# A change to a kernel

A Trainium2 kernel in Tile for eight cores. Each change is traced through the code before it is run; then its result is given, and at the end why.

## The inputs

From the reference program:

~~~python
D_MODEL = 1024
BATCH = 1
SEQ = 512
DEPTH = 1
ATTN_HEADS = 8
HEAD_DIM = 64
ATTN_WIDTH = ATTN_HEADS * HEAD_DIM
IDX_HEADS = 8
IDX_DIM = 64
TOPK_MAX = 256
Q_BLOCK = 128
POOL_WINDOWS = (2, 4, 8, 16)
POOL_GROUPS = len(POOL_WINDOWS)
POOL_WIDTH = D_MODEL - ATTN_WIDTH
POOL_GROUP_DIM = POOL_WIDTH // POOL_GROUPS
REL_BUCKETS = 32
REL_MAX_DIST = 128
N_GROUPS = 4
EXPERTS_PER_GROUP = 8
N_EXPERTS = N_GROUPS * EXPERTS_PER_GROUP
TOP_K_INNER = 2
D_EXPERT = 256
LN_EPS = 1e-5
DEEPNORM_ALPHA = (2 * DEPTH) ** 0.25
DEEPNORM_BETA = (8 * DEPTH) ** -0.25
Q_OFF = 0
K_OFF = Q_OFF + ATTN_WIDTH
V_OFF = K_OFF + ATTN_WIDTH
IQ_OFF = V_OFF + ATTN_WIDTH
IK_OFF = IQ_OFF + IDX_HEADS * IDX_DIM
IW_OFF = IK_OFF + IDX_DIM
P_OFF = IW_OFF + IDX_HEADS
IN_WIDTH = P_OFF + POOL_WIDTH
kernel_name = 'hybrid_dsa_pool_hmoe_deepnorm'
_drawn_inputs = setup_float32
def setup_float32(seed: int = 0) -> dict:
    key = jax.random.key(0)
    ks = jax.random.split(key, 17)
    nrm = lambda k, shape, s: jax.random.normal(k, shape, jnp.float32) * s
    col_scale = jnp.ones((IN_WIDTH,), jnp.float32).at[V_OFF:IQ_OFF].set(DEEPNORM_BETA)
    return {
        'x': nrm(ks[0], (BATCH, SEQ, D_MODEL), 1.0),
        'w_in': nrm(ks[1], (DEPTH, D_MODEL, IN_WIDTH), D_MODEL ** -0.5) * col_scale,
        'w_pool': nrm(ks[2], (DEPTH, POOL_GROUPS, POOL_GROUP_DIM, POOL_GROUP_DIM), POOL_GROUP_DIM ** -0.5),
        'pool_scale': 1.0 + nrm(ks[3], (DEPTH, POOL_WIDTH), 0.05),
        'w_out': nrm(ks[4], (DEPTH, D_MODEL, D_MODEL), D_MODEL ** -0.5) * DEEPNORM_BETA,
        'rel_bias': nrm(ks[5], (REL_BUCKETS, ATTN_HEADS), 0.5),
        'ln1_g': 1.0 + nrm(ks[6], (DEPTH, D_MODEL), 0.05),
        'ln1_b': nrm(ks[7], (DEPTH, D_MODEL), 0.02),
        'w_r1': nrm(ks[8], (DEPTH, D_MODEL, N_GROUPS), D_MODEL ** -0.5),
        'b_r1': nrm(ks[9], (DEPTH, N_GROUPS), 0.01),
        'w_r2': nrm(ks[10], (DEPTH, D_MODEL, N_EXPERTS), D_MODEL ** -0.5),
        'b_r2': nrm(ks[11], (DEPTH, N_EXPERTS), 0.01),
        'w_gate': nrm(ks[12], (DEPTH, N_EXPERTS, D_MODEL, D_EXPERT), D_MODEL ** -0.5),
        'w_up': nrm(ks[13], (DEPTH, N_EXPERTS, D_MODEL, D_EXPERT), D_MODEL ** -0.5),
        'w_down': nrm(ks[14], (DEPTH, N_EXPERTS, D_EXPERT, D_MODEL), D_EXPERT ** -0.5) * DEEPNORM_BETA,
        'ln2_g': 1.0 + nrm(ks[15], (DEPTH, D_MODEL), 0.05),
        'ln2_b': nrm(ks[16], (DEPTH, D_MODEL), 0.02),
    }
def setup_float32(seed=0):
    import zlib
    import numpy as np
    out = dict(_drawn_inputs(seed))
    spreads = {}
    factors = {'pool_scale': 3.225, 'rel_bias': 2.778, 'b_r1': 29.891, 'b_r2': 8.0, 'ln2_b': 2.861}
    for name, (base, spread) in spreads.items():
        noise = np.random.default_rng([zlib.crc32(name.encode()), seed]).standard_normal(out[name].shape)
        drawn = base * np.exp(spread * noise) if base else spread * noise
        out[name] = __import__('jax').numpy.asarray(drawn.astype(out[name].dtype))
    for name, factor in factors.items():
        out[name] = (out[name] * factor).astype(out[name].dtype)
    return out
def setup_inputs():
    return {k: jnp.asarray(v).astype(jnp.bfloat16) for k, v in setup_float32(0).items()}
~~~

## The kernel

This version passes the check below. Parts that the changes do not touch are left out, as marked.

~~~python
import math
from statistics import NormalDist
import ml_dtypes
import numpy as np
import concourse.bass as bass
from concourse import mybir
from concourse.libnrt import PhysicalAddress, get_dma_mask_from_physical, logical_to_physical_core_id
F = mybir.ActivationFunctionType
A = mybir.AluOpType
X = mybir.AxisListType.X
BF = mybir.dt.bfloat16
F32 = mybir.dt.float32
U32 = mybir.dt.uint32
I32 = mybir.dt.int32
ENG = mybir.EngineType
NEG = -1.0e30
LOW = -(2.0 ** 127)
ALPHA = 2.0 ** 0.25
EPS = 1e-5
GROUP = [list(range(8))]
CAP = 64
NIT = 4
def input_shard_spec():
    c = ("core_a", "core_b", "hbm")
    return {
        "x": (None, c, None),
        "w_gate": (None, c, None, None),
        "w_up": (None, c, None, None),
        "w_down": (None, c, None, None),
    }
def _rel_bucket(n):
    n = np.maximum(n, 0)
    nf = np.maximum(n, 1).astype(np.float32)
    large = 16 + (np.log(nf / np.float32(16)) / np.float32(math.log(8.0)) * np.float32(16)).astype(np.int32)
    large = np.minimum(large, 31)
    return np.where(n < 16, n, large)
def _consts():
    bf = ml_dtypes.bfloat16
    ident = np.eye(128, dtype=np.float32)
# ... lines 40 to 47 left out
    quad = np.tile(np.eye(32, dtype=np.float32), (4, 4)) / 1024.0
# ... lines 49 to 89 left out
def kernel(tc, ins, outs):
    nc = tc.nc
    PE, V, S, G = nc.tensor, nc.vector, nc.scalar, nc.gpsimd
# ... lines 93 to 98 left out
    tab_d = nc.dram_tensor("tab_scratch", [8, 1024], BF)
# ... lines 100 to 104 left out
        engines={ENG.PE, ENG.Activation, ENG.DVE, ENG.SP}
    ):
        def sb(name, shape, dt=BF, tag=None):
            return sp.tile(shape, dt, name=name, tag=tag or name)
        def ps(shape, dt=F32, tag="b"):
            return pp.tile(shape, dt, name="bank", tag=tag, bufs={"b": 3, "L": 4, "w": 1}[tag])
# ... lines 111 to 113 left out
        def warm(n, w=256):
            for _ in range(n * 512 // w):
                PE.matmul(p_warm[:, 0:w], lhsT=wz[:, 0:128], rhs=wz[:, 0:w], start=True, stop=True)
        def fill(n):
            for _ in range(n):
                PE.matmul(p_warm[:, 0:128], lhsT=wz[:, 0:128], rhs=wz[:, 0:128], start=True, stop=True)
# ... lines 120 to 122 left out
        ident = idd[:, 0:128]
# ... lines 124 to 148 left out
        wgu = sb("wgu", [128, 4, 2, 8, 256])
        wd = sb("wd", [128, 4, 2, 1024])
        loads = []
        def load(o, i, depth=3):
            d = nc.sync.dma_start(out=o, in_=i, allow_slow_non_contiguous=True)
            if len(loads) >= depth:
                tc.add_manual_dep(
                    d.ins, loads[-depth].ins.name,
                    mybir.DependencyInfo(mybir.DependencyClass.Sync, mybir.DependencyReason.DATA),
                    reason="bounded queue depth",
                )
            loads.append(d)
            return d
        def gated(d, gate):
            tc.add_manual_dep(
                d.ins, gate.ins.name,
                mybir.DependencyInfo(mybir.DependencyClass.Sync, mybir.DependencyReason.DATA),
                reason="exchange first",
            )
        V.memset(rbx[:], NEG)
        nc.sync.dma_start(out=xin[:], in_=xs_in[:, :])
        S.dma_start(out=idd[:], in_=id_d[:, :])
# ... lines 171 to 175 left out
        S.dma_start(out=row[:], in_=row_d[bass.ds(S.partition_id(), 1), :, :].rearrange("o p f -> (o p) f"))
# ... lines 177 to 217 left out
        S.dma_start(out=ohc[:], in_=oh_d[:, :])
        S.dma_start(out=rbx[0:32, :], in_=ins["rel_bias"][:, :])
# ... lines 220 to 234 left out
        ) as cc:
# ... lines 236 to 251 left out
            def iq_mm(h, p_iq, k0, k1):
                for k in range(k0, k1):
                    for j in (2 * h, 2 * h + 1):
                        PE.matmul(p_iq[:, j - 2 * h, :], lhsT=w_iq[:, k, j * 128:(j + 1) * 128], rhs=xd[:, k, 0, :], start=(k == 0 and j == 2 * h), stop=(k == 7), skip_group_check=True)
            def iq_copy(h, p_iq):
                jj = slice(2 * h, 2 * h + 2)
                V.tensor_copy(iqblk[0:64, jj, 0:64], p_iq[0:64])
                return V.tensor_copy(iqblk[64:128, jj, 64:128], p_iq[64:128])
            p_iq = [ps([128, 2, 64], tag="L") for _ in range(2)]
# ... lines 261 to 272 left out
            fill(4)
            cc.wait_inc(s_ik, i1, acquire=[ikA[:]])
            relu = sb("relu", [128, 4, 512])
            def dots(j):
                p_d = ps([128, 512], tag="L")
                PE.matmul(p_d[:], lhsT=iqblk[:, j, :], rhs=ikA[:], start=True, stop=True)
                return p_d
# ... lines 280 to 305 left out
            G.tensor_tensor(sig[:], mv[:, 1:2], halfc[:], op=A.pow)
            V.scalar_tensor_tensor(t[:], mv[:, 0:1], row[:, 0:1], row[:, 2:3], op0=A.mult, op1=A.add)
            cc.wait_inc(s_x, i2, acquire=[xA[:]])
            tok4 = (pidP % 2) * 256
            win0 = (pidP // 4 + (pidP + 2) // 8) * 128
            PE.matmul(p_s[:], lhsT=ident, rhs=caus[:], start=False, stop=True, skip_group_check=True)
            xb = sb("xb", [128, 512])
            S.activation(xb[:], p_s[:], F.Copy)
            p_k = ps([128, 256], tag="L")
            for k in range(8):
                PE.matmul(p_k[:], lhsT=wk[:, k, :], rhs=xA[:, k, bass.ds(tok4, 256)], start=(k == 0), stop=(k == 7))
            S.activation(ks[:], p_k[:], F.Copy)
            i3 = cc.remote_dma_broadcast_einops(kA[:], ks[:], remote_sem=s_k, repeat="R p f -> S p R f")
            off = 448 - pid * 64 + (pid // 4 + (pid + 2) // 8) * 128
            def toep(head0, nh, step):
                base = tab_d[head0:head0 + 1, bass.ds(off, 256)]
                return bass.AP(tensor=base.tensor, offset=base.offset, ap=[[1, 64], [step * 1024, nh], [1, 256]])
            wo_k = [4, 5, 6, 7, 0, 1, 2, 3]
            def wo_load(n, depth=3):
                for _ in range(n):
                    k = wo_k.pop(0)
                    load(w_o[:, k, :], wout[:, k, :], depth)
# ... lines 328 to 335 left out
            p_q = ps([64, 512], tag="L")
            for k in range(8):
                PE.matmul(p_q[:], lhsT=wq[:, k, :], rhs=xA[:, k, :], start=(k == 0), stop=(k == 7))
            S.activation(qs[:], p_q[:], F.Copy, scale=0.125)
            i3q = cc.remote_dma_broadcast_einops(qA[:], qs[:], remote_sem=s_q, rearrange="R p (S f) -> S p R f")
            p_vu = ps([128, 4, 128])
            for tt in range(4):
                for k in range(8):
                    PE.matmul(p_vu[:, tt, :], lhsT=xA[:, k, tt * 128:(tt + 1) * 128], rhs=wvu[:, k, :, :].rearrange("p a f -> p (a f)"), start=(k == 0), stop=(k == 7))
            vs_done = S.activation(vs[:], p_vu[:, :, 0:64], F.Copy)
            S.activation(us[:], p_vu[:, :, 64:128], F.Copy)
            warm(3)
            i4 = cc.remote_dma_broadcast_einops(vA[:], vs[:].rearrange("p t f -> p (t f)"), remote_sem=s_v, repeat="R p f -> S p R f")
            def gated_wo(n, gate):
                n0 = len(loads)
                wo_load(n)
                gated(loads[n0], gate)
            junk = sb("junk", [128, 512])
            cnt = sb("cnt", [128, NIT + 1], F32)
            tm = sb("tm", [128, 1], F32)
            V.scalar_tensor_tensor(t[:], sig[:], row[:, 1:2], t[:], op0=A.mult, op1=A.add)
            V.tensor_scalar(dn[:], row[:, 4:4 + NIT], sig[:], None, op0=A.mult)
            for n in range(NIT):
                c = cnt[:, n:n + 1]
                V.tensor_scalar(junk[:], xb[:], t[:], 0.0, op0=A.is_ge, op1=A.add, accum_out=c)
                V.scalar_tensor_tensor(tm[:], dn[:, n:n + 1], -121.0, t[:], op0=A.mult, op1=A.add)
                V.scalar_tensor_tensor(t[:], c, dn[:, n:n + 1], tm[:], op0=A.mult, op1=A.add)
            ind = sb("ind", [128, 512], F32)
            m = sb("m", [128, 1], F32)
# ... lines 365 to 370 left out
            bad = sb("bad", [128, 2], F32)
            V.tensor_scalar(ind[:], p_s[:], t[:], 0.0, op0=A.is_ge, op1=A.add, accum_out=c)
            V.scalar_tensor_tensor(y[:], ind[:], LOW, p_s[:], op0=A.mult, op1=A.add)
            V.tensor_tensor(m[:], row[:, 3:4], c, op=A.subtract)
            V.max(v8[:, 0:8], y[:])
            V.tensor_scalar(pen[:], row[:, 10:26], m[:], LOW, op0=A.is_ge, op1=A.mult)
            V.tensor_scalar(bad[:, 0:1], m[:], 16.5, None, op0=A.is_gt)
            V.scalar_tensor_tensor(v8b[:, 0:8], v8[:, 0:8], LOW / 2, pen[:, 0:8], op0=A.max, op1=A.add)
            V.scalar_tensor_tensor(bad[:, 1:2], m[:], -0.5, bad[:, 0:1], op0=A.is_lt, op1=A.add)
            p_fl = ps([1, 1])
            PE.matmul(p_fl[:], lhsT=bad[:, 1:2], rhs=onec[:], start=True, stop=True)
            fl = sb("fl", [1, 1], I32)
            S.activation(fl[:], p_fl[:], F.Copy)
            p_pl = ps([64, 4, 128])
            for o in range(4):
                PE.matmul(p_pl[:, o, :], lhsT=us[:, o, :], rhs=band[:, 0 if o == 0 else 1, :], start=True, stop=(o == 0))
                if o:
                    PE.matmul(p_pl[:, o, :], lhsT=us[:, o - 1, :], rhs=band[:, 2, :], start=False, stop=True)
            cc.wait_inc(s_q, i3q, acquire=[qA[:]])
            for a in range(2):
                pr = slice(a * 64, a * 64 + 64)
                S.activation(qblk[pr, :, a * 64:a * 64 + 64], qA[:].rearrange("p (j a) f -> p a j f", a=2)[:, a], F.Copy)
            V.match_replace(ind[:], v8b[:, 0:8], y[:], LOW)
            V.max(v8[:, 8:16], ind[:])
            V.scalar_tensor_tensor(v8b[:, 8:16], v8[:, 8:16], LOW / 2, pen[:, 8:16], op0=A.max, op1=A.add)
            V.match_replace(y[:], v8b[:, 8:16], ind[:], LOW)
            fv = nc.values_load(fl[0:1, 0:1], engines=(ENG.DVE,), min_val=0, max_val=128)
            V.tensor_scalar(mb[:], y[:], -1.0e38, NEG, op0=A.is_gt, op1=A.mult)
            p_sc = ps([128, 4])
            for g in range(4):
                PE.matmul(p_sc[:, g:g + 1], lhsT=psrow[0:1, g * 128:(g + 1) * 128], rhs=ones[0:1, 0:1], start=True, stop=True)
            pls_done = S.activation(pls[:], p_pl[:].rearrange("p a b -> p (a b)"), F.Copy)
            i5 = cc.remote_dma_broadcast_einops(plA[:], pls[:], remote_sem=s_pl, rearrange="R p (S f) -> S p R f")
            G.iota(cf[:, 0:64], [[1, CAP]], base=-4096, channel_multiplier=0, allow_small_or_imprecise_dtypes=True)
            G.iota(cf[:, 64:72], [[CAP, 8]], base=CAP, channel_multiplier=0, allow_small_or_imprecise_dtypes=True)
            S.activation(pscale[:], p_sc[:], F.Copy)
            oA = sb("oA", [128, 2, 8, 256])
            gated(G.memset(oA[:], 0.0), pls_done)
            def small(o, i):
                nc.sync.dma_start(out=o, in_=i, allow_slow_non_contiguous=True)
            def spread(j, n):
                base = ins[n][0:1, :]
                small(gq[:, j, :], bass.AP(tensor=base.tensor, offset=base.offset, ap=[[256, 4], [0, 32], [1, 256]]))
# ... lines 414 to 422 left out
            for e in range(4):
                for m, n in ((0, "w_gate"), (1, "w_up")):
                    src = ins[n][0][e].rearrange("(k p) n -> p k n", p=128)
                    for h in range(2):
                        moe_loads.append((wgu[:, e, m, 4 * h:4 * h + 4], src[:, 4 * h:4 * h + 4]))
            for h in range(2):
                for e in range(4):
                    src = ins["w_down"][0][e].rearrange("(k p) n -> p k n", p=128)
                    moe_loads.append((wd[:, e, :, h * 512:(h + 1) * 512], src[:, :, h * 512:(h + 1) * 512]))
            def moe_load(n, gate=None):
                for _ in range(n):
                    d = load(*moe_loads.pop(0), depth=4)
                    if gate is not None:
                        gated(d, gate)
            moe_load(1)
# ... lines 438 to 443 left out
            p_l = [ps([128, 512], tag="L") for _ in range(4)]
            warm(4)
            cc.wait_inc(s_k, i3, acquire=[kA[:]])
            for j in range(4):
                PE.matmul(p_l[j][:], lhsT=qblk[:, j, :], rhs=kA[:, 2 * j:2 * j + 2, :].rearrange("p t f -> p (t f)"), start=True, stop=False, skip_group_check=True)
                PE.matmul(p_l[j][:, bass.ds(win0, 256)], lhsT=jrev, rhs=bias[:, j, :], start=False, stop=True, skip_group_check=True)
            cc.wait_inc(s_v, i4, acquire=[vA[:]])
            cc.wait_inc(s_pl, i5, acquire=[plA[:]])
        catT = sb("catT", [128, 8, 64])
        with tc.If(fv > 0):
            m8 = sb("m8", [128, 8], F32)
            V.tensor_copy(y[:], p_s[:])
# ... lines 456 to 459 left out
            V.tensor_scalar(y[:], y[:], -1.0e38, NEG, op0=A.is_gt, op1=A.mult)
            V.tensor_tensor(mb[:], y[:], ind[:], op=A.add)
        lg = sb("lg", [128, 4, 512], F32)
        P = sb("P", [128, 4, 512])
# ... lines 464 to 467 left out
        PT = sb("PT", [128, 4, 4, 128])
        def soft1(j):
            V.tensor_tensor_reduce(lg[:, j, :], p_l[j][:], mb[:], -1.0, 3.0e38, A.add, A.min, nmax[:, j:j + 1])
            S.activation(P[:, j, :], lg[:, j, :], F.Exp, scale=-1.0, bias=nmax[:, j:j + 1], accum_out=den[:, j:j + 1])
        def soft2(*js):
            for j in js:
                V.reciprocal(rden[:, j:j + 1], den[:, j:j + 1])
            for j in js:
                V.tensor_scalar(dg[:, j, :], ident, rden[:, j:j + 1], None, op0=A.mult)
        def trans(j):
            p_t = ps([128, 4, 128], tag="L")
            for tt in range(4):
                PE.matmul(p_t[:, tt, :], lhsT=P[:, j, tt * 128:(tt + 1) * 128], rhs=dg[:, j, :], start=True, stop=True)
            return p_t
        def evac(j, p_t, dve):
            if dve:
                V.tensor_copy(PT[:, j], p_t[:])
            else:
                S.activation(PT[:, j], p_t[:], F.Copy)
        def pv(j, tag="b"):
            p_av = ps([128, 64], tag=tag)
            for a in range(2):
                h = 2 * j + a
                for tt in range(4):
                    PE.matmul(p_av[a * 64:a * 64 + 64, :], lhsT=vA[:, h, tt * 64:(tt + 1) * 64], rhs=PT[:, j, tt, a * 64:a * 64 + 64], start=(tt == 0), stop=(tt == 3), skip_group_check=True)
            return p_av
        def cat(j, p_av, dve):
            if dve:
                V.tensor_copy(catT[:, j, :], p_av[:])
            else:
                S.activation(catT[:, j, :], p_av[:], F.Copy)
        def oproj(j):
            for hf in range(2):
                PE.matmul(p_o[hf * 64:hf * 64 + 64, :], lhsT=catT[:, j, :], rhs=w_o[:, j, hf * 512:(hf + 1) * 512], start=False, stop=(j == 3), skip_group_check=True)
        for j in range(3):
            soft1(j)
# ... lines 504 to 508 left out
        V.tensor_tensor(catT[:, 4:8, :], p_m[:], pscale[:].unsqueeze(2).to_broadcast([128, 4, 64]), op=A.mult)
        V.tensor_scalar(dg[:, 0, :], ident, rden[:, 0:1], None, op0=A.mult)
        soft1(3)
        p_o = ps([128, 512])
        def pool_o(k, first=False):
            for hf in range(2):
                PE.matmul(p_o[hf * 64:hf * 64 + 64, :], lhsT=catT[:, k, :], rhs=w_o[:, k, hf * 512:(hf + 1) * 512], start=first, stop=False, skip_group_check=True)
        fill(14)
        pool_o(4, True)
# ... lines 518 to 523 left out
        t2 = trans(2)
        evac(0, t0, False)
        soft2(3)
        evac(1, t1, True)
        t3 = trans(3)
        evac(2, t2, False)
        evac(3, t3, True)
        a0 = pv(0)
        cat(0, a0, False)
        a1 = pv(1)
        cat(1, a1, False)
        a2 = pv(2, "L")
        cat(2, a2, False)
        S.preload_act_table(F.Sqrt)
        oproj(0)
# ... lines 539 to 541 left out
        p_gb = [ps([128, 512], tag="L") for _ in range(2)]
        def spread_gb(j):
            for hf in range(2):
                PE.matmul(p_gb[j][hf * 64:hf * 64 + 64, :], lhsT=ones[0:1, 0:64], rhs=gb[0:1, j, hf * 512:(hf + 1) * 512], start=True, stop=True, skip_group_check=True)
        oproj(2)
        oproj(3)
        p_v1 = ps([128, 1])
        PE.matmul(p_v1[:], lhsT=onesf[:], rhs=epsr[:, 1:2], start=True, stop=False)
        spread_gb(0)
        G.tensor_copy(wr[:, :, :, 0:4], wr1[:])
        G.tensor_copy(wr[:, :, :, 8:40], wr2[:])
        def ln_a(res, parts, w, mat, nm, wn=0):
            yy = sb("yy" + nm, [128, w], F32)
            sq = sb("sq" + nm, [128, w])
            n = len(parts)
            st = sb("st" + nm, [128, 2 * n], F32)
            p_st = ps([128, 2])
            warm(wn)
            PE.matmul(p_st[:], lhsT=onesf[:], rhs=epsr[:], start=True, stop=False)
            for h, p_y in enumerate(parts):
                hs = slice(h * w // n, (h + 1) * w // n)
                V.scalar_tensor_tensor(yy[:, hs], res[:, hs], ALPHA, p_y, op0=A.mult, op1=A.add, accum_out=st[:, 2 * h:2 * h + 1])
                S.activation(sq[:, hs], yy[:, hs], F.Square, accum_out=st[:, 2 * h + 1:2 * h + 2])
                PE.matmul(p_st[:], lhsT=mat, rhs=st[:, 2 * h:2 * h + 2], start=False, stop=(h == n - 1))
            return yy, p_st
        def ln_b(yy, p_st, w, g, nm):
            nv = sb("nv" + nm, [128, 1], F32)
            sd = sb("sd" + nm, [128, 1], F32)
            u1 = sb("u1" + nm, [128, w], F32)
            V.tensor_scalar(nv[:], p_st[:, 0:1], p_st[:, 0:1], p_st[:, 1:2], op0=A.mult, op1=A.subtract)
            S.activation(sd[:], nv[:], F.Sqrt, scale=-1.0)
            V.scalar_tensor_tensor(u1[:], yy[:], p_st[:, 0:1], g, op0=A.subtract, op1=A.mult)
            return sd, u1
        def ln_c(sd, u1, b, o):
            V.reciprocal(sd[:], sd[:])
            return V.scalar_tensor_tensor(o, u1[:], sd[:], b, op0=A.mult, op1=A.add)
        hb = sb("hb", [128, 512])
        yy = sb("yy1", [128, 512], F32)
# ... lines 580 to 584 left out
        p_mu = ps([128, 1])
        hv = [slice(0, 256), slice(256, 512)]
        for h in range(2):
            V.scalar_tensor_tensor(yy[:, hv[h]], xr[:, hv[h]], ALPHA, p_o[:, hv[h]], op0=A.mult, op1=A.add, accum_out=st[:, h:h + 1])
            PE.matmul(p_mu[:], lhsT=pairm[:], rhs=st[:, h:h + 1], start=(h == 0), stop=(h == 1))
        S.activation(sq[:, hv[0]], yy[:, hv[0]], F.Square, accum_out=st[:, 2:3])
        V.scalar_tensor_tensor(sq[:, hv[1]], yy[:, hv[1]], 1.0, yy[:, hv[1]], op0=A.mult, op1=A.mult, accum_out=st[:, 3:4])
        for h in range(2):
            PE.matmul(p_v1[:], lhsT=pairm[:], rhs=st[:, 2 + h:3 + h], start=False, stop=(h == 1))
        V.tensor_copy(nv[:, 1:2], p_mu[:])
        V.scalar_tensor_tensor(u1[:], yy[:], p_mu[:, 0:1], p_gb[0][:], op0=A.subtract, op1=A.mult)
        V.tensor_scalar(nv[:, 0:1], p_mu[:], nv[:, 1:2], p_v1[:, 0:1], op0=A.mult, op1=A.subtract)
        S.activation(sd[:], nv[:, 0:1], F.Sqrt, scale=-1.0)
        spread_gb(1)
        warm(6)
        S.preload_act_table(F.Exp)
        hb_done = ln_c(sd, u1, p_gb[1][:], hb[:])
        hA = sb("hA", [128, 4, 1024], tag="w_iq")
        cA = sb("cA", [128, 4, 4])
        recv = sb("recv", [128, 2, 2, 1024], tag="xA")
        yp = sb("yp", [128, 4, 1024], tag="w_o")
        with tc.collective(replica_groups=GROUP, shared_outs=[hA[:], cA[:], recv[:], oA[:]], sems=9) as cc:
            s_h0, s_h1, s_c = cc.sems[0:3]
            s_y, s_o = cc.sems[3:7], cc.sems[7:9]
            j0 = cc.remote_dma_broadcast_einops(hA[:, :, 0:512], hb[0:64, :], remote_sem=s_h0, repeat="R (t i) f -> S (R i) t f", sizes=dict(t=4, i=16))
            j1 = cc.remote_dma_broadcast_einops(hA[:, :, 512:1024], hb[64:128, :], remote_sem=s_h1, repeat="R (t i) f -> S (R i) t f", sizes=dict(t=4, i=16))
            hT = sb("hT", [128, 2, 4, 64])
            p_h = ps([128, 4, 128], BF)
            for k in range(4):
                PE.transpose(p_h[:, k, :], hb[:].rearrange("p (j k) -> p k j", k=4)[:, k, :], ident)
            hT_done = V.tensor_copy(hT[:].rearrange("p h c t -> p c h t"), p_h[:].rearrange("p c (h t) -> p c h t", h=2))
            moe_load(1, hT_done)
            p_r = ps([64, 40])
            PE.matmul(p_r[:], lhsT=ones[0:1, 0:64], rhs=br[:], start=True, stop=False)
            for k in range(8):
                PE.matmul(p_r[:], lhsT=hT[:, k // 4, k % 4, :], rhs=wr[:, k // 4, k % 4, :], start=False, stop=(k == 7))
            hbq = sb("hbq", [128, 2, 256])
            warm(4)
            p_hq = ps([128, 2, 256])
            for half in range(2):
                for cq in range(4):
                    h0 = (cq // 2) * 64 + half * 32
                    PE.matmul(p_hq[cq * 32:cq * 32 + 32, half, :], lhsT=ident[:, h0:h0 + 32], rhs=hb[:, (cq % 2) * 256:(cq % 2) * 256 + 256], start=(half == 0), stop=True, skip_group_check=True, tile_position=(0, cq * 32))
            warm(6)
            V.tensor_reduce(top1[:, 0:1], p_r[:, 0:4], axis=X, op=A.max)
            gmr = sb("gmr", [64, 8], F32)
            V.match_replace(gmr[:], top1[:], p_r[:, 0:8], LOW)
            ngm = sb("ngm", [64, 1], F32)
            V.tensor_scalar(ngm[:], top1[:, 0:1], -1.0, None, op0=A.mult)
            gpen = sb("gpen", [64, 4], F32)
            V.tensor_scalar(gpen[:], gmr[:, 0:4], LOW / 2, NEG, op0=A.is_gt, op1=A.mult)
            lsel = sb("lsel", [64, 32], F32)
            V.tensor_tensor(lsel[:].rearrange("p (g e) -> p g e", g=4), p_r[:, 8:40].rearrange("p (g e) -> p g e", g=4), gpen[:].unsqueeze(2).to_broadcast([64, 4, 8]), op=A.add)
            eg = sb("eg", [64, 4], F32)
            seg = sb("seg", [64, 1], F32)
# ... lines 640 to 642 left out
            nem = sb("nem", [64, 1], F32)
            V.tensor_scalar(nem[:], em[:, 0:1], -1.0, None, op0=A.mult)
            V.tensor_copy(top2[:, 0:2], em[:, 0:2])
            rseg = sb("rseg", [64, 1], F32)
# ... lines 647 to 650 left out
            E = sb("E", [64, 32], F32)
            S.activation(E[:], lsel[:], F.Exp, bias=nem[:])
            S.preload_act_table(F.Silu)
            S.activation(hbq[:], p_hq[:], F.Copy)
            S.activation(quadm[:], cbf[:, 256:384], F.Copy)
            mrk = sb("mrk", [64, 32], F32)
            V.match_replace(mrk[:], top2[:], lsel[:], LOW)
# ... lines 658 to 665 left out
            spread(1, "ln2_b")
            j2 = cc.remote_dma_broadcast_einops(cA[:], cmb[:], remote_sem=s_c, rearrange="R (t i) (S e) -> S (R i) t e", sizes=dict(t=4, i=16, e=4))
            cc.wait_inc(s_h0, j0, acquire=[hA[:, :, 0:512]])
            cc.wait_inc(s_h1, j1, acquire=[hA[:, :, 512:1024]])
            cc.wait_inc(s_c, j2, acquire=[cA[:]])
            msk = sb("msk", [128, 4, 4])
            V.tensor_scalar(msk[:], cA[:], 0.0, None, op0=A.is_gt)
            p_ca = ps([128, 2, 4])
            p_cb = ps([128, 3, 4])
            p_c = [p_ca[:, 0, :], p_ca[:, 1, :], p_cb[:, 0, :], p_cb[:, 1, :], p_cb[:, 2, :]]
            for tt in range(4):
                for tp in range(tt + 1):
                    PE.matmul(p_c[tt], lhsT=strict if tp == tt else ones, rhs=msk[:, tp, :], start=(tp == 0), stop=(tp == tt))
            for tp in range(4):
                PE.matmul(p_c[4], lhsT=ones, rhs=msk[:, tp, :], start=(tp == 0), stop=(tp == 3))
            posf = sb("posf", [128, 4, 4], F32)
            mx = sb("mx", [1, 1], F32)
            nj = sb("nj", [1, 8], F32)
            nxf = sb("nxf", [1, 1], F32)
            nxi = sb("nxi", [1, 1], I32)
            D = sb("D", [128, 4, 4, CAP])
            xg = sb("xg", [128, 8, 4 * CAP])
            wsl = sb("wsl", [128, 2], F32)
            DT = sb("DT", [128, 2, 4, 128])
            ys = sb("ys", [128, 2, 1024])
            sg = [sb("sg%d" % e, [128, 2, CAP], F32) for e in range(4)]
            aT = [sb("aT%d" % e, [128, 2, CAP]) for e in range(4)]
            yx = sb("yx", [128, 4, 1024], tag="lg")
            small_ops = [
                lambda: None,
                lambda: V.tensor_reduce(mx[:], p_cb[0:1, 2, :], axis=X, op=A.max),
                lambda: V.tensor_scalar(nj[:], thr[0:1, :], mx[:], 0.0, op0=A.is_lt, op1=A.add, accum_out=nxf[:]),
                lambda: V.tensor_scalar(nxi[:], nxf[:], 4.0, None, op0=A.mult),
            ]
            for tt in range(4):
                V.tensor_tensor(D[:, tt], iota.unsqueeze(1).to_broadcast([128, 4, CAP]), p_c[tt].unsqueeze(2).to_broadcast([128, 4, CAP]), op=A.is_equal)
                small_ops[tt]()
            V.tensor_copy(posf[:, 0:2], p_ca[:])
            V.tensor_copy(posf[:, 2:4], p_cb[:, 0:2])
            def gather(kks, acts):
                p_gs = [ps([128, 2, 4 * CAP], tag="L") for _ in kks]
                for tt in range(4):
                    for kk, p_g in zip(kks, p_gs):
                        for b in range(2):
                            k = kk * 2 + b
                            PE.matmul(p_g[:, b, :], lhsT=hA[:, tt, k * 128:(k + 1) * 128], rhs=D[:, tt].rearrange("p e c -> p (e c)"), start=(tt == 0 and b == 0), stop=(tt == 3), skip_group_check=True)
                for kk, p_g, act in zip(kks, p_gs, acts):
                    if act:
                        S.activation(xg[:, kk * 2:kk * 2 + 2, :], p_g[:], F.Copy)
                    else:
                        V.tensor_copy(xg[:, kk * 2:kk * 2 + 2, :], p_g[:])
            gather((0, 1), (True, True))
            nx = nc.values_load(nxi[0:1, 0:1], engines=(ENG.PE, ENG.Activation, ENG.DVE, ENG.Pool, ENG.SP), min_val=0, max_val=32)
            D2 = sb("D2", [128, 4, CAP])
            Dw = sb("Dw", [128, 4, CAP])
            xr2 = sb("xr2", [CAP, 1024], tag="plA")
            xg2 = sb("xg2", [128, 8, CAP], tag="kA")
            DT2 = sb("DT2", [CAP, 4, 128], tag="P")
            ys2 = sb("ys2", [CAP, 1024], tag="relu")
            sg2 = sb("sg2", [CAP, 256], F32)
            ar2 = sb("ar2", [CAP, 256])
            aT2 = sb("aT2", [128, 2, CAP])
            def gate_up(e):
                p_f = ps([128, 2, 2, CAP], tag="L")
                for mm in range(2):
                    for f in range(2):
                        for k in range(8):
                            PE.matmul(p_f[:, mm, f, :], lhsT=wgu[:, e, mm, k, f * 128:(f + 1) * 128], rhs=xg[:, k, e * CAP:(e + 1) * CAP], start=(k == 0), stop=(k == 7))
                S.activation(sg[e][:], p_f[:, 0], F.Silu)
                V.tensor_tensor(aT[e][:], sg[e][:], p_f[:, 1], op=A.mult)
            def down():
                for hf in range(2):
                    for pr in range(2):
                        p_y = ps([128, 512])
                        for a in range(2):
                            e = pr * 2 + a
                            for f in range(2):
                                PE.matmul(p_y[a * 64:a * 64 + 64, :], lhsT=aT[e][:, f, :], rhs=wd[:, e, f, hf * 512:(hf + 1) * 512], start=(f == 0), stop=(f == 1), skip_group_check=True)
                        if pr:
                            V.tensor_scalar(ys[:, pr, hf * 512:(hf + 1) * 512], p_y[:], wsl[:, pr:pr + 1], None, op0=A.mult)
                        else:
                            S.activation(ys[:, pr, hf * 512:(hf + 1) * 512], p_y[:], F.Copy, scale=wsl[:, pr:pr + 1])
            def combine(tts, hf):
                p_ys = [ps([128, 512], tag="L") for _ in tts]
                order = [(pr, a) for pr in range(2) for a in range(2)]
                if tts[0] or hf:
                    order = [(pr, a) for a in range(2) for pr in range(2)]
                for pr, a in order:
                        tt, p_y = tts[a], p_ys[a]
                        PE.matmul(p_y[:], lhsT=DT[:, pr, tt, :], rhs=ys[:, pr, hf * 512:(hf + 1) * 512], start=(pr == 0), stop=(pr == 1))
                for tt, p_y in zip(tts, p_ys):
                    o = yp[:, tt, hf * 512:(hf + 1) * 512]
                    if tt % 2:
                        V.tensor_copy(o, p_y[:])
                    else:
                        S.activation(o, p_y[:], F.Copy)
            gather((2, 3), (False, True))
            p_w = ps([128, 2, 4])
            for pr in range(2):
                for tt in range(4):
                    PE.matmul(p_w[:, pr, :], lhsT=D[:, tt, 2 * pr:2 * pr + 2, :].rearrange("p e c -> p (e c)"), rhs=cA[:, tt, :], start=(tt == 0), stop=(tt == 3))
            for pr in range(2):
                for a in range(2):
                    S.activation(wsl[a * 64:a * 64 + 64, pr:pr + 1], p_w[a * 64:a * 64 + 64, pr, 2 * pr + a:2 * pr + a + 1], F.Copy)
            for pr in range(2):
                p_t = ps([128, 4, 128], BF)
                for tt in range(4):
                    PE.transpose(p_t[:, tt, :], D[:, tt, 2 * pr:2 * pr + 2, :].rearrange("p e c -> p (e c)"), ident)
                V.tensor_copy(DT[:, pr], p_t[:])
            nxv = nc.values_load(nxi[0:1, 0:1], engines=(ENG.DVE,), min_val=0, max_val=32)
            for e in range(4):
                gate_up(e)
            down()
            with tc.If(nx > 0):
                V.memset(yx[:], 0.0)
                with tc.For_i(0, nx) as i:
                    e = i % 4
                    pe = posf[:, :, bass.ds(e, 1)]
                    V.tensor_scalar(pe, pe, -float(CAP), None, op0=A.add)
                    V.tensor_tensor(D2[:], iota.unsqueeze(1).to_broadcast([128, 4, CAP]), pe.to_broadcast([128, 4, CAP]), op=A.is_equal)
                    V.tensor_tensor(Dw[:], D2[:], cA[:, :, bass.ds(e, 1)].to_broadcast([128, 4, CAP]), op=A.mult)
                    for hf in range(2):
                        p_g = ps([CAP, 512])
                        for tt in range(4):
                            PE.matmul(p_g[:], lhsT=D2[:, tt, :], rhs=hA[:, tt, hf * 512:(hf + 1) * 512], start=(tt == 0), stop=(tt == 3))
                        V.tensor_copy(xr2[:, hf * 512:(hf + 1) * 512], p_g[:])
                    p_t = ps([128, 8, CAP], BF)
                    for k in range(8):
                        PE.transpose(p_t[:, k, :], xr2[:, k * 128:(k + 1) * 128], ident[0:CAP, 0:CAP])
                    V.tensor_copy(xg2[:], p_t[:])
                    p_f = ps([CAP, 2, 256])
                    for mm in range(2):
                        for k in range(8):
                            PE.matmul(p_f[:, mm, :], lhsT=xg2[:, k, :], rhs=wgu[:, bass.ds(e, 1), mm, k, :].rearrange("p o f -> p (o f)"), start=(k == 0), stop=(k == 7))
                    S.activation(sg2[:], p_f[:, 0, :], F.Silu)
                    V.tensor_tensor(ar2[:], sg2[:], p_f[:, 1, :], op=A.mult)
                    p_t = ps([128, 2, CAP], BF)
                    for f in range(2):
                        PE.transpose(p_t[:, f, :], ar2[:, f * 128:(f + 1) * 128], ident[0:CAP, 0:CAP])
                    V.tensor_copy(aT2[:], p_t[:])
                    p_t = ps([CAP, 4, 128], BF)
                    for tt in range(4):
                        PE.transpose(p_t[:, tt, :], Dw[:, tt, :], ident)
                    V.tensor_copy(DT2[:], p_t[:])
                    for hf in range(2):
                        hs = slice(hf * 512, (hf + 1) * 512)
                        p_y = ps([CAP, 512])
                        for f in range(2):
                            PE.matmul(p_y[:], lhsT=aT2[:, f, :], rhs=wd[:, bass.ds(e, 1), f, hs].rearrange("p o f -> p (o f)"), start=(f == 0), stop=(f == 1))
                        V.tensor_copy(ys2[:, hs], p_y[:])
                        for tt in range(4):
                            p_y = ps([128, 512])
                            PE.matmul(p_y[:], lhsT=DT2[:, tt, :], rhs=ys2[:, hs], start=True, stop=True)
                            V.tensor_tensor(yx[:, tt, hs], p_y[:], yx[:, tt, hs], op=A.add)
            for half in range(2):
                tp = slice(2 * half, 2 * half + 2)
                for hf in range(2):
                    hs = slice(hf * 512, (hf + 1) * 512)
                    combine((2 * half, 2 * half + 1), hf)
                    with tc.If(nxv > 0):
                        V.tensor_tensor(yp[:, tp, hs], yp[:, tp, hs], yx[:, tp, hs], op=A.add)
                    jy = cc.remote_dma_broadcast_einops(
                        recv[:, half, :, hs], yp[:, tp, hs], remote_sem=s_y[2 * half + hf],
                        rearrange="R (S i) t f -> S (R i) t f", sizes=dict(i=16))
                    cc.wait_inc(s_y[2 * half + hf], jy, acquire=[recv[:, half, :, hs]])
            ob = sb("ob", [128, 2, 256])
            S.preload_act_table(F.Sqrt)
            def z_sum(half):
                p_z = ps([128, 256])
                for cq in range(4):
                    for t in range(2):
                        PE.matmul(p_z[cq * 32:cq * 32 + 32, :], lhsT=cbf[:, 384 + t * 32:416 + t * 32], rhs=recv[:, half, t, cq * 256:cq * 256 + 256], start=(t == 0), stop=(t == 1), skip_group_check=True, tile_position=(0, cq * 32))
                return p_z
            args = []
            for half in range(2):
                p_z = z_sum(half)
                args.append(ln_a(hbq[:, half], [p_z[:]], 256, quadm[:], "2%d" % half))
                if half == 0:
                    args[0] = ln_b(*args[0], 256, gq[:, 0, :], "20")
            ln_c(*args[0], gq[:, 1, :], ob[:, 0])
            args[1] = ln_b(*args[1], 256, gq[:, 0, :], "21")
            ln_c(*args[1], gq[:, 1, :], ob[:, 1])
            for arm in tc.SwitchCoreId([ENG.Pool], n=128):
                me = arm.logical
                first = me - me % 8
                phys = [logical_to_physical_core_id(first + r, arm.node_id_4, trn_type="TRN2") for r in range(8)]
                masks = [get_dma_mask_from_physical(q, phys[0]) for q in phys]
                to = PhysicalAddress.from_phys(phys[0], node_id=arm.node_id_4)
                for half in range(2):
                    cc.remote_dma(oA[:, half, me % 8], ob[:, half], remote_sem=s_o[half], pid=to.pnc, routing_id=to.rid, dma_engine_mask=masks[me % 8])
                if me % 8 == 0:
                    for half in range(2):
                        cc.wait_inc(s_o[half], sum(bin(q).count("1") for q in masks), acquire=[oA[:, half]])
        ov = out.rearrange("(r h t) (c f) -> h c t r f", r=8, h=2, c=4)
        for half in range(2):
            for cq in range(4):
                (nc.sync if cq % 2 else S).dma_start(out=ov[half, cq], in_=oA[cq * 32:cq * 32 + 32, half])
~~~

## The check

Each version is built for the chip and then run in the instruction-level simulator with its race detector on. The run must end, and the outputs must be finite and agree with the reference within bounds. A version can fail by a data race, a semaphore race, a deadlock, NaN or inf, wrong values, a read of memory that it has not written, or a refusal by the build. The simulator fills memory that was never written with NaN and refuses most reads of bytes that still belong to an earlier tile. Tile gives a tile its slot at its first write; tiles of one tag take their slots in the order in which the code first writes them, while other ready work may be reordered; a deadlock over slots is found when the kernel is built. The race detector takes semaphore waits and drains, with what follows from them, as order. Queue order serves between TensorE's matmuls and transposes, except in the row-tile case below; on another engine it does not order a compute instruction's write after an earlier compute instruction's read, whatever the distance. It also counts as data races, when nothing orders them, two engines on one PSUM bank and 32-partition quadrant, reads included; two matmuls from different row tiles of one tiling mode into one bank and quadrant; and two Pool instructions in which different Q7 cores both read or both write the same 16 partitions, the cores being counted from each operand's start partition. A wait on an engine's compute instruction covers its earlier compute instructions. Most reads of SBUF or PSUM bytes last written under another tensor's name are refused, padding included.

## Change 1, to the kernel above

~~~diff
--- before.py
+++ after.py
@@ -722,60 +722,9 @@
             xg2 = sb("xg2", [128, 8, CAP], tag="kA")
             DT2 = sb("DT2", [CAP, 4, 128], tag="P")
             ys2 = sb("ys2", [CAP, 1024], tag="relu")
-            sg2 = sb("sg2", [CAP, 256], F32)
+            sg2 = sb("sgo", [CAP, 256], F32)
             ar2 = sb("ar2", [CAP, 256])
-            aT2 = sb("aT2", [128, 2, CAP])
-            def gate_up(e):
-                p_f = ps([128, 2, 2, CAP], tag="L")
-                for mm in range(2):
-                    for f in range(2):
-                        for k in range(8):
-                            PE.matmul(p_f[:, mm, f, :], lhsT=wgu[:, e, mm, k, f * 128:(f + 1) * 128], rhs=xg[:, k, e * CAP:(e + 1) * CAP], start=(k == 0), stop=(k == 7))
-                S.activation(sg[e][:], p_f[:, 0], F.Silu)
-                V.tensor_tensor(aT[e][:], sg[e][:], p_f[:, 1], op=A.mult)
-            def down():
-                for hf in range(2):
-                    for pr in range(2):
-                        p_y = ps([128, 512])
-                        for a in range(2):
-                            e = pr * 2 + a
-                            for f in range(2):
-                                PE.matmul(p_y[a * 64:a * 64 + 64, :], lhsT=aT[e][:, f, :], rhs=wd[:, e, f, hf * 512:(hf + 1) * 512], start=(f == 0), stop=(f == 1), skip_group_check=True)
-                        if pr:
-                            V.tensor_scalar(ys[:, pr, hf * 512:(hf + 1) * 512], p_y[:], wsl[:, pr:pr + 1], None, op0=A.mult)
-                        else:
-                            S.activation(ys[:, pr, hf * 512:(hf + 1) * 512], p_y[:], F.Copy, scale=wsl[:, pr:pr + 1])
-            def combine(tts, hf):
-                p_ys = [ps([128, 512], tag="L") for _ in tts]
-                order = [(pr, a) for pr in range(2) for a in range(2)]
-                if tts[0] or hf:
-                    order = [(pr, a) for a in range(2) for pr in range(2)]
-                for pr, a in order:
-                        tt, p_y = tts[a], p_ys[a]
-                        PE.matmul(p_y[:], lhsT=DT[:, pr, tt, :], rhs=ys[:, pr, hf * 512:(hf + 1) * 512], start=(pr == 0), stop=(pr == 1))
-                for tt, p_y in zip(tts, p_ys):
-                    o = yp[:, tt, hf * 512:(hf + 1) * 512]
-                    if tt % 2:
-                        V.tensor_copy(o, p_y[:])
-                    else:
-                        S.activation(o, p_y[:], F.Copy)
-            gather((2, 3), (False, True))
-            p_w = ps([128, 2, 4])
-            for pr in range(2):
-                for tt in range(4):
-                    PE.matmul(p_w[:, pr, :], lhsT=D[:, tt, 2 * pr:2 * pr + 2, :].rearrange("p e c -> p (e c)"), rhs=cA[:, tt, :], start=(tt == 0), stop=(tt == 3))
-            for pr in range(2):
-                for a in range(2):
-                    S.activation(wsl[a * 64:a * 64 + 64, pr:pr + 1], p_w[a * 64:a * 64 + 64, pr, 2 * pr + a:2 * pr + a + 1], F.Copy)
-            for pr in range(2):
-                p_t = ps([128, 4, 128], BF)
-                for tt in range(4):
-                    PE.transpose(p_t[:, tt, :], D[:, tt, 2 * pr:2 * pr + 2, :].rearrange("p e c -> p (e c)"), ident)
-                V.tensor_copy(DT[:, pr], p_t[:])
-            nxv = nc.values_load(nxi[0:1, 0:1], engines=(ENG.DVE,), min_val=0, max_val=32)
-            for e in range(4):
-                gate_up(e)
-            down()
+            aT2 = sb("aTo", [128, 2, CAP])
             with tc.If(nx > 0):
                 V.memset(yx[:], 0.0)
                 with tc.For_i(0, nx) as i:
@@ -817,17 +766,84 @@
                             p_y = ps([128, 512])
                             PE.matmul(p_y[:], lhsT=DT2[:, tt, :], rhs=ys2[:, hs], start=True, stop=True)
                             V.tensor_tensor(yx[:, tt, hs], p_y[:], yx[:, tt, hs], op=A.add)
+            def gate_up(e):
+                p_f = ps([128, 2, 2, CAP], tag="L")
+                for mm in range(2):
+                    for f in range(2):
+                        for k in range(8):
+                            PE.matmul(p_f[:, mm, f, :], lhsT=wgu[:, e, mm, k, f * 128:(f + 1) * 128], rhs=xg[:, k, e * CAP:(e + 1) * CAP], start=(k == 0), stop=(k == 7))
+                S.activation(sg[e][:], p_f[:, 0], F.Silu)
+                V.tensor_tensor(aT[e][:], sg[e][:], p_f[:, 1], op=A.mult)
+            def down(*parts):
+                    for hf, pr in parts:
+                        p_y = ps([128, 512])
+                        for a in range(2):
+                            e = pr * 2 + a
+                            for f in range(2):
+                                PE.matmul(p_y[a * 64:a * 64 + 64, :], lhsT=aT[e][:, f, :], rhs=wd[:, e, f, hf * 512:(hf + 1) * 512], start=(f == 0), stop=(f == 1), skip_group_check=True)
+                        if pr:
+                            V.tensor_scalar(ys[:, pr, hf * 512:(hf + 1) * 512], p_y[:], wsl[:, pr:pr + 1], None, op0=A.mult)
+                        else:
+                            S.activation(ys[:, pr, hf * 512:(hf + 1) * 512], p_y[:], F.Copy, scale=wsl[:, pr:pr + 1])
+            acc = {}
+            def mix(tt, hf, pr):
+                if pr == 0:
+                    acc[tt, hf] = ps([128, 512], tag="L")
+                p_y = acc[tt, hf]
+                PE.matmul(p_y[:], lhsT=DT[:, pr, tt, :], rhs=ys[:, pr, hf * 512:(hf + 1) * 512], start=(pr == 0), stop=(pr == 1))
+                if pr == 1:
+                    o = yp[:, tt, hf * 512:(hf + 1) * 512]
+                    if tt % 2:
+                        V.tensor_copy(o, p_y[:])
+                    else:
+                        S.activation(o, p_y[:], F.Copy)
+            def send(half, hf):
+                tp = slice(2 * half, 2 * half + 2)
+                hs = slice(hf * 512, (hf + 1) * 512)
+                with tc.If(nxv > 0):
+                    V.tensor_tensor(yp[:, tp, hs], yp[:, tp, hs], yx[:, tp, hs], op=A.add)
+                return cc.remote_dma_broadcast_einops(
+                    recv[:, half, :, hs], yp[:, tp, hs], remote_sem=s_y[2 * half + hf],
+                    rearrange="R (S i) t f -> S (R i) t f", sizes=dict(i=16))
+            gather((2, 3), (False, True))
+            p_w = ps([128, 2, 4])
+            for pr in range(2):
+                for tt in range(4):
+                    PE.matmul(p_w[:, pr, :], lhsT=D[:, tt, 2 * pr:2 * pr + 2, :].rearrange("p e c -> p (e c)"), rhs=cA[:, tt, :], start=(tt == 0), stop=(tt == 3))
+            for pr in range(2):
+                for a in range(2):
+                    S.activation(wsl[a * 64:a * 64 + 64, pr:pr + 1], p_w[a * 64:a * 64 + 64, pr, 2 * pr + a:2 * pr + a + 1], F.Copy)
+            for pr in range(2):
+                p_t = ps([128, 4, 128], BF)
+                for tt in range(4):
+                    PE.transpose(p_t[:, tt, :], D[:, tt, 2 * pr:2 * pr + 2, :].rearrange("p e c -> p (e c)"), ident)
+                V.tensor_copy(DT[:, pr], p_t[:])
+            nxv = nc.values_load(nxi[0:1, 0:1], engines=(ENG.DVE,), min_val=0, max_val=32)
+            for e in range(4):
+                gate_up(e)
+            down((0, 0), (0, 1), (1, 0))
+            for tt, pr in ((0, 0), (1, 0), (0, 1), (1, 1)):
+                mix(tt, 0, pr)
+            down((1, 1))
+            jy = {}
+            jy[0, 0] = send(0, 0)
+            mix(0, 1, 0)
+            mix(1, 1, 0)
+            mix(2, 0, 0)
+            mix(2, 0, 1)
+            mix(0, 1, 1)
+            mix(1, 1, 1)
+            jy[0, 1] = send(0, 1)
+            mix(3, 0, 0)
+            mix(3, 0, 1)
+            jy[1, 0] = send(1, 0)
+            for tt in (2, 3):
+                for pr in range(2):
+                    mix(tt, 1, pr)
+            jy[1, 1] = send(1, 1)
             for half in range(2):
-                tp = slice(2 * half, 2 * half + 2)
                 for hf in range(2):
-                    hs = slice(hf * 512, (hf + 1) * 512)
-                    combine((2 * half, 2 * half + 1), hf)
-                    with tc.If(nxv > 0):
-                        V.tensor_tensor(yp[:, tp, hs], yp[:, tp, hs], yx[:, tp, hs], op=A.add)
-                    jy = cc.remote_dma_broadcast_einops(
-                        recv[:, half, :, hs], yp[:, tp, hs], remote_sem=s_y[2 * half + hf],
-                        rearrange="R (S i) t f -> S (R i) t f", sizes=dict(i=16))
-                    cc.wait_inc(s_y[2 * half + hf], jy, acquire=[recv[:, half, :, hs]])
+                    cc.wait_inc(s_y[2 * half + hf], jy[half, hf], acquire=[recv[:, half, :, hf * 512:(hf + 1) * 512]])
             ob = sb("ob", [128, 2, 256])
             S.preload_act_table(F.Sqrt)
             def z_sum(half):
~~~

### Trace

1. The diff, hunk by hunk.
 - Hunk 1, names: `sg2` becomes `sb("sgo", [CAP, 256], F32)` and `aT2` becomes `sb("aTo", [128, 2, CAP])`, which are two new SBUF tags.
 - Hunk 1, removal: `gate_up`, `down`, `combine`, `gather((2, 3))`, `p_w`/`wsl`, the `DT` transposes, the `nxv` load and the calls leave their place before `tc.If(nx > 0)`.
 - Hunk 2, re-insertion: the same code comes after the overflow loop. `down` takes (hf, pr) parts; `mix` replaces `combine` (tag "L"); `send` holds the If and the broadcast into `recv` on `s_y`.
 - Hunk 2, calls: `down`, `mix` and `send` are interleaved.
 - Hunk 2, waits: the four `cc.wait_inc` calls now follow all four sends.

2. The new names. Before the change, `sg = [sb("sg%d" % e, ...)]` also makes a tile of tag "sg2" for e=2, and `aT` one of tag "aT2". The loop's `sg2`/`aT2` shared those tags after `gate_up(2)` and `down()` had finished. With the loop first, sharing would reverse the order of first writes against uses. Tags "sgo" and "aTo" remove the sharing, so `sg[2]` and `aT[2]` keep their own slots. Inside the loop `S.activation(sg2[:], p_f[:, 0, :], F.Silu)` writes all 256 columns before `V.tensor_tensor(ar2[:], sg2[:], ...)` reads, and `V.tensor_copy(aT2[:], p_t[:])` writes before the matmul reads. Closed.

3. Space. Tag "sg2" was 1024 B (256 fp32) and is now 2*64*4 = 512 B; "sgo" adds 1024 B. "aT2" stays 256 B and "aTo" adds 256 B. Net growth is 768 B per partition. The total cannot be formed, because many tiles are on left-out lines; the growth is small.

4. Does the loop read anything that the moved block used to write? It reads `posf`, `cA`, `hA`, `iota`, `ident`, `wgu`, `wd`, and its own tiles. `posf` is filled by `V.tensor_copy(posf[:, 0:2], p_ca[:])` and the `2:4` copy, both above the loop. `hA` and `cA` were acquired through `s_h0`, `s_h1`, `s_c`. `wgu`/`wd` come from `load` DMAs; formerly `gate_up` and `down` waited on these first, now the loop may be the first reader. The loads are tracked writes to the tiles and Tile makes the semaphores, with a dynamic `bass.ds(e, 1)` slice touching the whole expert axis. Some `moe_load` calls are on left-out lines, all above this place, and the diff leaves them alone. Closed on the printed lines.

5. Does the loop spoil what the moved block reads? `gather((2, 3))` needs `D` and `hA`; the loop writes `D2`, `Dw`, `posf`, `xr2`, `xg2`, `DT2`, `ys2`, `sg2`, `ar2`, `aT2`, `yx`. None is `D`, `xg`, `cA`, `DT`, `ys`, `wsl`. The borrowed tags "plA", "kA", "P", "relu", "lg" belong to attention tiles whose last reads (`p_m`, score matmuls, `trans`, `dots`, `soft1`) come before the layer norm. `nxi` is not written again, so `nxv`, loaded after the loop, equals `nx`. `yx` is memset only if `nx > 0` and read only if `nxv > 0`: the same value on each core.

6. PSUM tag "b" (3 slots). At the loop `p_ca` and `p_cb` end with the `posf` copies and `small_ops`; `p_w` now comes later. In a trip the tiles are taken one at a time: `p_g`, `p_g`, `p_t`, `p_f`, `p_t`, `p_t`, `p_y` and so on, each evacuated by a line right after. No tile is held across the loop in tag "b".

7. PSUM tag "L" (4 slots). `gather((0, 1))` takes two, evacuated before the loop. `gather((2, 3))` takes two, `gate_up` four in turn, each released by its `tensor_tensor`. Then first writes by `mix`: (0,0), (1,0); both end with pr=1 and their evacuations. Then (0,1), (1,1), (2,0): three open at most. (2,0) closes, then (0,1) and (1,1), then (3,0), (2,1), (3,1). Does any first write wait on a release that stands behind it? (2,0) is the fifth tile counted from (0,0), and the evacuation of (0,0) is written earlier. (3,0) is the sixth, and the evacuation of (1,0) is also written earlier. No cycle.

8. Is `ys` written before each `mix` reads it? `down((0, 0), (0, 1), (1, 0))` writes hf 0 for both pr, and hf 1 pr 0. The first four mixes read hf 0. `down((1, 1))` writes hf 1 pr 1. `mix(0, 1, 0)` and `mix(1, 1, 0)` read hf 1 pr 0; `mix(0, 1, 1)` reads hf 1 pr 1 after it. The last loop reads hf 1, both pr. Each accumulator gets pr 0 with `start=True` and pr 1 with `stop=True` exactly once; eight (tt, hf) pairs in all.

9. Do interleaved groups clear each other's bits? The Trainium skill's PSUM page says `first_mm` clears one 2 KiB bank on the written quadrants. Each acc tile is 512 fp32, one whole bank, so open groups lie in distinct banks. In `down`, the halves are partitions 0-63 and 64-127, in disjoint quadrants.

10. Sends. `send(0, 0)` reads `yp[:, 0:2, 0:512]`, complete after `mix(1, 0, 1)`. `send(0, 1)` follows `mix(1, 1, 1)`; `send(1, 0)` follows `mix(3, 0, 1)`; `send(1, 1)` follows the last loop. Each broadcast writes another slice `recv[:, half, :, hs]` with its own semaphore `s_y[2 * half + hf]`: 0, 1, 2, 3. The conditional add precedes its broadcast in the same function, as a tracked write of `yp`.

11. Deferred waits. Can a wait be met by another increment? Each `s_y` semaphore gets one broadcast, and `jy[half, hf]` is its own count; the keys written are (0,0), (0,1), (1,0), (1,1) and the same four are read. Can a core hang? Every core issues all four sends without a y wait between them, so no core waits on a peer that waits on it. `z_sum(half)` reads `recv` only after both acquires of that half, which cover columns 0:512 and 512:1024. Loop trip counts differ between cores, but the loop contains no collective operation. Several broadcasts outstanding at once already occur as `j0`, `j1`, `j2`, each with its own semaphore.

12. Leftovers. `combine` has no other caller in the printed tail. The names `tp` and `hs` are local to `send`, and nothing later reads them. In `mix` odd tt goes to VectorE and even to ScalarE, both legal readers of PSUM writing bf16 to SBUF. The new `e` in `down` is a local Python integer, so the loop's register `e` does not leak into it.

13. Weighing. No certain fault is found. The riskiest new access is the loop reading `wgu`/`wd` before the main experts do, closed by tracked DMA writes; next are the interleaved accumulators, closed by one bank per acc and by releases written before each reuse. The remaining doubt is the 768 B and the left-out lines. The forecast is that the version passes.

Verdict before the run: it passes the check (chance of passing: 87 in 100).

### Result

The version passed the check.

## Why change 1 passed

A near version deadlocked:

~~~text
concourse.bass_interp.DeadlockException: Deadlock detected!
Tile aT2_968 (needed by I-1162, BassTileConditionalBlock from kernel.py::783) is waiting for a slot of tag 'aT2' (without tag= or offset=, a tile's tag is its name) of pool 's' (bufs=1); all of that tag's slots are held by aT2_914.
If the tiles on a line above must be live at the same time, raise bufs= for their tag or give some of them another tag.
Core 0, ins I-1263, InstMatmult from kernel.py::752 deadlocked waiting for instruction I-1162, BassTileConditionalBlock from kernel.py::783 to start in instruction I-1263
[cut]
~~~

From that version to this one:

~~~diff
--- before.py
+++ after.py
@@ -723,62 +723,7 @@
             DT2 = sb("DT2", [CAP, 4, 128], tag="P")
             ys2 = sb("ys2", [CAP, 1024], tag="relu")
-            sg2 = sb("sg2", [CAP, 256], F32)
+            sg2 = sb("sgo", [CAP, 256], F32)
             ar2 = sb("ar2", [CAP, 256])
-            aT2 = sb("aT2", [128, 2, CAP])
-            def gate_up(e):
-                p_f = ps([128, 2, 2, CAP], tag="L")
-                for mm in range(2):
-                    for f in range(2):
-                        for k in range(8):
-                            PE.matmul(p_f[:, mm, f, :], lhsT=wgu[:, e, mm, k, f * 128:(f + 1) * 128], rhs=xg[:, k, e * CAP:(e + 1) * CAP], start=(k == 0), stop=(k == 7))
-                S.activation(sg[e][:], p_f[:, 0], F.Silu)
-                V.tensor_tensor(aT[e][:], sg[e][:], p_f[:, 1], op=A.mult)
-            def down(*parts):
-                    for hf, pr in parts:
-                        p_y = ps([128, 512])
-                        for a in range(2):
-                            e = pr * 2 + a
-                            for f in range(2):
-                                PE.matmul(p_y[a * 64:a * 64 + 64, :], lhsT=aT[e][:, f, :], rhs=wd[:, e, f, hf * 512:(hf + 1) * 512], start=(f == 0), stop=(f == 1), skip_group_check=True)
-                        if pr:
-                            V.tensor_scalar(ys[:, pr, hf * 512:(hf + 1) * 512], p_y[:], wsl[:, pr:pr + 1], None, op0=A.mult)
-                        else:
-                            S.activation(ys[:, pr, hf * 512:(hf + 1) * 512], p_y[:], F.Copy, scale=wsl[:, pr:pr + 1])
-            acc = {}
-            def mix(tt, hf, pr):
-                if pr == 0:
-                    acc[tt, hf] = ps([128, 512], tag="L")
-                p_y = acc[tt, hf]
-                PE.matmul(p_y[:], lhsT=DT[:, pr, tt, :], rhs=ys[:, pr, hf * 512:(hf + 1) * 512], start=(pr == 0), stop=(pr == 1))
-                if pr == 1:
-                    o = yp[:, tt, hf * 512:(hf + 1) * 512]
-                    if tt % 2:
-                        V.tensor_copy(o, p_y[:])
-                    else:
-                        S.activation(o, p_y[:], F.Copy)
-            def send(half, hf):
-                tp = slice(2 * half, 2 * half + 2)
-                hs = slice(hf * 512, (hf + 1) * 512)
-                with tc.If(nxv > 0):
-                    V.tensor_tensor(yp[:, tp, hs], yp[:, tp, hs], yx[:, tp, hs], op=A.add)
-                return cc.remote_dma_broadcast_einops(
-                    recv[:, half, :, hs], yp[:, tp, hs], remote_sem=s_y[2 * half + hf],
-                    rearrange="R (S i) t f -> S (R i) t f", sizes=dict(i=16))
-            p_w = ps([128, 2, 4])
-            for pr in range(2):
-                for tt in range(4):
-                    PE.matmul(p_w[:, pr, :], lhsT=D[:, tt, 2 * pr:2 * pr + 2, :].rearrange("p e c -> p (e c)"), rhs=cA[:, tt, :], start=(tt == 0), stop=(tt == 3))
-            for pr in range(2):
-                for a in range(2):
-                    S.activation(wsl[a * 64:a * 64 + 64, pr:pr + 1], p_w[a * 64:a * 64 + 64, pr, 2 * pr + a:2 * pr + a + 1], F.Copy)
-            for pr in range(2):
-                p_t = ps([128, 4, 128], BF)
-                for tt in range(4):
-                    PE.transpose(p_t[:, tt, :], D[:, tt, 2 * pr:2 * pr + 2, :].rearrange("p e c -> p (e c)"), ident)
-                V.tensor_copy(DT[:, pr], p_t[:])
-            nxv = nc.values_load(nxi[0:1, 0:1], engines=(ENG.DVE,), min_val=0, max_val=32)
-            for e in range(4):
-                gate_up(e)
-            down((0, 0), (0, 1), (1, 0))
+            aT2 = sb("aTo", [128, 2, CAP])
             with tc.If(nx > 0):
                 V.memset(yx[:], 0.0)
@@ -822,4 +767,60 @@
                             PE.matmul(p_y[:], lhsT=DT2[:, tt, :], rhs=ys2[:, hs], start=True, stop=True)
                             V.tensor_tensor(yx[:, tt, hs], p_y[:], yx[:, tt, hs], op=A.add)
+            def gate_up(e):
+                p_f = ps([128, 2, 2, CAP], tag="L")
+                for mm in range(2):
+                    for f in range(2):
+                        for k in range(8):
+                            PE.matmul(p_f[:, mm, f, :], lhsT=wgu[:, e, mm, k, f * 128:(f + 1) * 128], rhs=xg[:, k, e * CAP:(e + 1) * CAP], start=(k == 0), stop=(k == 7))
+                S.activation(sg[e][:], p_f[:, 0], F.Silu)
+                V.tensor_tensor(aT[e][:], sg[e][:], p_f[:, 1], op=A.mult)
+            def down(*parts):
+                    for hf, pr in parts:
+                        p_y = ps([128, 512])
+                        for a in range(2):
+                            e = pr * 2 + a
+                            for f in range(2):
+                                PE.matmul(p_y[a * 64:a * 64 + 64, :], lhsT=aT[e][:, f, :], rhs=wd[:, e, f, hf * 512:(hf + 1) * 512], start=(f == 0), stop=(f == 1), skip_group_check=True)
+                        if pr:
+                            V.tensor_scalar(ys[:, pr, hf * 512:(hf + 1) * 512], p_y[:], wsl[:, pr:pr + 1], None, op0=A.mult)
+                        else:
+                            S.activation(ys[:, pr, hf * 512:(hf + 1) * 512], p_y[:], F.Copy, scale=wsl[:, pr:pr + 1])
+            acc = {}
+            def mix(tt, hf, pr):
+                if pr == 0:
+                    acc[tt, hf] = ps([128, 512], tag="L")
+                p_y = acc[tt, hf]
+                PE.matmul(p_y[:], lhsT=DT[:, pr, tt, :], rhs=ys[:, pr, hf * 512:(hf + 1) * 512], start=(pr == 0), stop=(pr == 1))
+                if pr == 1:
+                    o = yp[:, tt, hf * 512:(hf + 1) * 512]
+                    if tt % 2:
+                        V.tensor_copy(o, p_y[:])
+                    else:
+                        S.activation(o, p_y[:], F.Copy)
+            def send(half, hf):
+                tp = slice(2 * half, 2 * half + 2)
+                hs = slice(hf * 512, (hf + 1) * 512)
+                with tc.If(nxv > 0):
+                    V.tensor_tensor(yp[:, tp, hs], yp[:, tp, hs], yx[:, tp, hs], op=A.add)
+                return cc.remote_dma_broadcast_einops(
+                    recv[:, half, :, hs], yp[:, tp, hs], remote_sem=s_y[2 * half + hf],
+                    rearrange="R (S i) t f -> S (R i) t f", sizes=dict(i=16))
+            gather((2, 3), (False, True))
+            p_w = ps([128, 2, 4])
+            for pr in range(2):
+                for tt in range(4):
+                    PE.matmul(p_w[:, pr, :], lhsT=D[:, tt, 2 * pr:2 * pr + 2, :].rearrange("p e c -> p (e c)"), rhs=cA[:, tt, :], start=(tt == 0), stop=(tt == 3))
+            for pr in range(2):
+                for a in range(2):
+                    S.activation(wsl[a * 64:a * 64 + 64, pr:pr + 1], p_w[a * 64:a * 64 + 64, pr, 2 * pr + a:2 * pr + a + 1], F.Copy)
+            for pr in range(2):
+                p_t = ps([128, 4, 128], BF)
+                for tt in range(4):
+                    PE.transpose(p_t[:, tt, :], D[:, tt, 2 * pr:2 * pr + 2, :].rearrange("p e c -> p (e c)"), ident)
+                V.tensor_copy(DT[:, pr], p_t[:])
+            nxv = nc.values_load(nxi[0:1, 0:1], engines=(ENG.DVE,), min_val=0, max_val=32)
+            for e in range(4):
+                gate_up(e)
+            down((0, 0), (0, 1), (1, 0))
             for tt, pr in ((0, 0), (1, 0), (0, 1), (1, 1)):
                 mix(tt, 0, pr)
~~~

The easiest place to break was the tag that two unrelated tiles used to share. `aT = [sb("aT%d" % e, ...)]` already makes a tile of tag "aT2" for e=2, and the loop asked for `sb("aT2", ...)` again; the message gives that tag bufs=1. In the near version `gate_up` and `down((0, 0), (0, 1), (1, 0))` stood before the overflow loop, and `down((1, 1))` stood after it. That last part reads `aT[2]`, so `aT2_914` is still live at the loop. The message says `aT2_968`, needed by the conditional block, waits for the one slot held by `aT2_914`, while a matmul from line 752 waits for that block to start. By the line numbers in the diff's header, 783 is `with tc.If(nx > 0):` and 752 is the matmul in `mix`, which is called after the loop. The matmuls of `down((1, 1))`, which must run before `aT2_914` is released, are written after the block as well.

The passing version differs in two ways that touch this tag (its diff also adds the line `gather((2, 3), (False, True))`). `aT2 = sb("aTo", [128, 2, CAP])` and `sg2 = sb("sgo", ...)` give the loop its own slots, and the whole main-expert block now follows the loop, so no `aT[e]` is live across it. Either one removes this cycle; with the loop first, sharing would also have been served in order. "sgo" is not what the message names: `sg[2]` ends in `gate_up(2)`, before the near version's loop.

The rule, one slot per tag until release where bufs=1, comes from the message and the slot order that the check states.

On a chip. No chip run of this version is shown, and a pass in the simulator leaves that open.

The trace in hindsight. The forecast was right. Step 2 dealt with one of the two differences, either of which removes the cycle: the loop's names no longer share tags "sg2" and "aT2" with `sg[2]` and `aT[2]`. Step 2 is false in "sharing would reverse the order of first writes against uses": the loop's tile would be written and released first, `aT[2]` after it, an order one slot serves. Step 5 is false in naming `dots` among the last reads of the borrowed tags: the printed `dots` reads `iqblk` and `ikA`, and the reads of `relu` are on left-out lines. Step 7's "three open at most" fits (0,1), (1,1), (2,0), and recounting holds. Step 7's "(2,0) is the fifth tile counted from (0,0)" also recounts. Step 3's 768 B is correct: the new tags take 1024 + 256 = 1280 B, and "sg2", which held 1024 B as the larger of two, falls by 512 B to 512 B: 1280 - 512 = 768. The pass settles the space doubt. The loop-first weight reads run only on a core where `nx` is above 0, and nothing printed shows that the run had one.

To carry over. When a block is split or moved across a conditional loop, list the tiles whose generated names (such as "aT%d") coincide with the loop's tags, and check that none of them that is written before the loop is still to be read after it.
